# A change to a kernel

A Trainium2 kernel in raw Bass. Each change is traced through the code before it is run; then its result is given, and at the end why.

## The inputs

From the reference program:

~~~python
D_MODEL = 1024
BATCH = 1
SEQ = 128
DEPTH = 2
DEC_BATCH = 1
DEC_SEQ = 512
PAST_LEN = 256
GRID_W = 64
HEAD_DIM = 64
N_Q_HEADS = 8
N_KV_HEADS = 2
GQA_GROUP = N_Q_HEADS // N_KV_HEADS
ATTN_WIDTH = N_Q_HEADS * HEAD_DIM
KV_WIDTH = N_KV_HEADS * HEAD_DIM
CONV_WIDTH = D_MODEL // 2
CONV_K = 3
POOL_WIDTH = D_MODEL // 2
POOL_WINDOWS = (2, 4, 8, 16)
POOL_GROUP = POOL_WIDTH // len(POOL_WINDOWS)
MIX_WIDTH = CONV_WIDTH + ATTN_WIDTH
EVEN_IN = 3 * CONV_WIDTH + ATTN_WIDTH + 2 * KV_WIDTH
ODD_IN = ATTN_WIDTH + 2 * KV_WIDTH + POOL_WIDTH
EVEN_SPLITS = (CONV_WIDTH, 2 * CONV_WIDTH, 3 * CONV_WIDTH, 3 * CONV_WIDTH + ATTN_WIDTH, 3 * CONV_WIDTH + ATTN_WIDTH + KV_WIDTH)
ODD_SPLITS = (ATTN_WIDTH, ATTN_WIDTH + KV_WIDTH, ATTN_WIDTH + 2 * KV_WIDTH)
Q_BLOCK = 128
WINDOW = 128
D_FF = 2816
N_EXPERTS = 8
TOP_K = 2
D_FF_EXPERT = 1024
ROPE_THETA = 10000.0
EPS = 1e-6
N_EVEN = (DEPTH + 1) // 2
N_ODD = DEPTH // 2
kernel_name = 'hybrid_flow_prefix_trunk'
~~~

The reference program's inputs, by name, type and shape:

~~~text
x_prompt: float32 [1, 128, 1024]
x_sample: float32 [1, 512, 1024]
cache_k: float32 [1, 2, 2, 256, 64]
cache_v: float32 [1, 2, 2, 256, 64]
c: float32 [1, 1024]
c_ctx: float32 [1024]
norm1: float32 [2, 1024]
norm2: float32 [2, 1024]
w_mod: float32 [2, 1024, 6144]
b_mod: float32 [2, 6144]
ev_w_in: float32 [1, 1024, 2304]
ev_conv: float32 [1, 3, 512]
ev_q_norm: float32 [1, 64]
ev_k_norm: float32 [1, 64]
ev_w_out: float32 [1, 1024, 1024]
od_w_in: float32 [1, 1024, 1280]
od_q_norm: float32 [1, 64]
od_k_norm: float32 [1, 64]
od_sink: float32 [1, 8]
od_pool_w: float32 [1, 4, 128, 128]
od_pool_scale: float32 [1, 512]
od_w_out: float32 [1, 1024, 1024]
ffn_w1: float32 [1, 1024, 2816]
ffn_w3: float32 [1, 1024, 2816]
ffn_w2: float32 [1, 2816, 1024]
moe_router: float32 [1, 1024, 8]
moe_router_b: float32 [1, 8]
moe_w1: float32 [1, 8, 1024, 1024]
moe_w3: float32 [1, 8, 1024, 1024]
moe_w2: float32 [1, 8, 1024, 1024]
~~~

## The kernel

This version passes the check below. Parts that the changes do not touch are left out, as marked.

~~~python
from contextlib import ExitStack
import concourse.bass as bass
from concourse import mybir
F32 = mybir.dt.float32
F32R = mybir.dt.float32r
I32 = mybir.dt.int32
U32 = mybir.dt.uint32
ALU = mybir.AluOpType
ACT = mybir.ActivationFunctionType
AX = mybir.AxisListType.X
P = 128
D = 1024
KT = D // P
LAT, CTX = 512, 128
TOK = LAT + CTX
TT = TOK // P
HALF = TOK // 2
PAST = 256
HD = 64
# ... lines 20 to 43 left out
KEYS = PAST + TOK
KEY_TILES = KEYS // P
UNITS = 10
CTX_UNITS = 8
# ... lines 48 to 53 left out
T_ATT = (18, 144)
# ... lines 55 to 68 left out
O_ATT = (5, 20)
# ... lines 70 to 78 left out
    out, at = {}, 0
# ... lines 80 to 98 left out
def attn_tiles(layer, u):
# ... lines 100 to 102 left out
    for t in range((PAST + LAT) // P):
# ... lines 104 to 106 left out
        else:
            masks = {b + o: m for o, m in ((-1, 0), (1, 1)) if 0 <= b + o < 4}
            out.append((t, max(b - 1, 0), min(b + 2, 4), masks))
    return out
def build(nc, xT_d, kept_d, mixer_d, route_d, iota_d, slots0_d, cond_d, condT_d, wsh_d, wmod_d, ws_d, y_d, newk_d, newv_d, rows_d, slots_d, gates_d):
    with ExitStack() as ctx:
        def sb(name, shape, dt=F32, scope=ctx):
            return scope.enter_context(nc.sbuf_tensor(name, shape, dt))
        def sem(name):
            return ctx.enter_context(nc.semaphore(name))
# ... lines 117 to 130 left out
        def tA(c, n=TOK):
            return tmpA[:, c * PADW:c * PADW + n]
        def tB(c, n=TOK):
            return tmpB[:, c * PADW:c * PADW + n]
        with ExitStack() as r:
            mod_first = [sb("mod_first0", [P, 8, D], F32, r)]
            with ExitStack() as r2:
                mod_first.append(sb("mod_first1", [P, 8, D], F32, r2))
        with ExitStack() as r:
            h_hi = sb("h_hi", [P, KT, TOK], F32R, r)
            h_lo = sb("h_lo", [P, KT, TOK], F32R, r)
        with ExitStack() as r:
            h32 = sb("h32", [P, KT, TOK], F32, r)
        with ExitStack() as r:
            sb("h_again", [P, 2 * KT * TOK], F32, r)
            with ExitStack() as r2:
                mix_hi = sb("mix_hi", [P, KT, TOK], F32R, r2)
                mix_lo = sb("mix_lo", [P, KT, TOK], F32R, r2)
                q = sb("q", [P, 4, TOK], F32, r2)
# ... lines 150 to 155 stand in the diff
                z_rot = sb("z_rot", [P, 2, LAT], F32, r2)
                rstd_wide = sb("rstd_wide", [P, TOK], F32, r2)
                sb("gap1", [P, KT * TOK - 2 * LAT - TOK], F32, r2)
                dump = sb("dump", [P, D], F32, r2)
            with ExitStack() as r2:
                fh_hi = sb("fh_hi", [P, 8, TOK], F32R, r2)
                fh_lo = sb("fh_lo", [P, 8, TOK], F32R, r2)
            with ExitStack() as r2:
                tok = sb("tok", [P, TT, D], F32, r2)
                six = sb("six", [P, 6, D], F32, r2)
                with ExitStack() as r3:
                    e_hl = sb("e_hl", [P, 8, 2 * CAP], F32R, r3)
                route = sb("route", [P, NROUTE], F32, r2)
                rt = sb("rt", [P, 12, TT * NE], F32, r2)
                rc = sb("rc", [P, 6, 20], F32, r2)
                size = sb("size", [P, 5, NE], F32, r2)
# ... lines 172 to 181 left out
        with ExitStack() as r:
            keysA = [sb(f"keysA{i}", [P, KEYS], F32R, r) for i in range(2)]
            keysB = [sb(f"keysB{i}", [P, KEYS], F32R, r) for i in range(2)]
            vals = [sb(f"vals{i}", [P, KEY_TILES, P], F32, r) for i in range(2)]
            qA = [sb(f"qA{i}", [P, 512], F32R, r) for i in range(2)]
            qB = [sb(f"qB{i}", [P, 512], F32R, r) for i in range(2)]
            probs = [sb(f"probs{i}", [P, 512], F32, r) for i in range(3)]
            masks_r = sb("masks_r", [P, 2, P], F32R, r)
            ident_r = sb("ident_r", [P, P], F32R, r)
            spread = sb("spread", [P, 5 * P], F32, r)
            den_row = sb("den_row", [P, 2, P], F32, r)
# ... lines 193 to 205 left out
        rows, gate_rows, y = six[:, 0:2], six[:, 2:4], six[:, 4:6]
# ... lines 207 to 215 left out
        rowmax = sb("rowmax", [P, 2, 4])
# ... lines 217 to 231 left out
        pp = [ctx.enter_context(nc.psum_tensor(f"pp{i}", [P, 1024], F32)) for i in range(2)]
        pm = ctx.enter_context(nc.psum_tensor("pm", [P, 1024], F32))
        popr = ctx.enter_context(nc.psum_tensor("popr", [P, 1024], F32))
        po, prow = popr[:, 0:512], popr[:, 512:1024]
        kept_in, mixer_in, route_in, pool_moved = (sem(n) for n in ("kept_in", "mixer_in", "route_in", "pool_moved"))
        slab_in = [sem(f"slab_in{i}") for i in range(4)]
        mod_in = [sem(f"mod_in{i}") for i in range(2)]
        w_hi_done, w_lo_done = sem("w_hi_done"), sem("w_lo_done")
        mod_first_in = [sem(f"mod_first_in{i}") for i in range(4)]
        sh_in = [sem(f"sh_in{i}") for i in range(len(SHIFT_PARTS))]
        x_halves = [sem(f"x_half{i}") for i in range(2)]
        condT_in, root_turned, condT_ready, sh_done, sh_row, sh_turned = (sem(n) for n in ("condT_in", "root_turned", "condT_ready", "sh_done", "sh_row", "sh_turned"))
        cond_in, cond_ready, mod_used, mod_kept = (sem(n) for n in ("cond_in", "cond_ready", "mod_used", "mod_kept"))
        tile_done = sem("tile_done")
        tile_free = [sem(f"tile_free{i}") for i in range(2)]
        pm_done, pm_free, po_done, po_free = sem("pm_done"), sem("pm_free"), sem("po_done"), sem("po_free")
        sq_ready, sq_used, scaled, h_hi_done, h_ready = (sem(n) for n in ("sq_ready", "sq_used", "scaled", "h_hi_done", "h_ready"))
        prod_hi, prod_lo = sem("prod_hi"), sem("prod_lo")
        zsq_ready, sums_done, root_ready, rstd_ready, spread_done, rotated, k_hi_done = (sem(n) for n in (
            "zsq_ready", "sums_done", "root_ready", "rstd_ready", "spread_done", "rotated", "k_hi_done"))
        pooled, pool_hi, pads_zero = sem("pooled"), sem("pool_hi"), sem("pads_zero")
        pool_step, cached_ready, keys_ready, q_hi_done, q_lo_done, max_ready, max_turned, max_in, sink_in = (sem(n) for n in (
            "pool_step", "cached_ready", "keys_ready", "q_hi_done", "q_lo_done", "max_ready", "max_turned", "max_in", "sink_in"))
        scores_done, exp_done, values_done, inverse_done, out_ready, out_hi_done, out_kept = (sem(n) for n in (
# ... lines 256 to 262 stand in the diff
            sem(n) for n in ("onehot_ready", "from_found", "from_kept", "to_kept", "dve_step"))
        rows_in, rows_out, x_out, turned = (sem(n) for n in ("rows_in", "rows_out", "x_out", "turned"))
        slots_set, meta_ready, meta_out, slots_in = (sem(n) for n in ("slots_set", "meta_ready", "meta_out", "slots_in"))
        gates_out, gates_in, gates_ready = (sem(n) for n in ("gates_out", "gates_in", "gates_ready"))
        g_hi_done, out_done, y_kept, e_turned = (sem(n) for n in ("g_hi_done", "out_done", "y_kept", "e_turned"))
        copied, silu_done, gated = sem("copied"), sem("silu_done"), sem("gated")
        low_copied, low_added = sem("low_copied"), sem("low_added")
# ... lines 270 to 274 left out
        pieces = ((0, HALF, 0), (HALF, LAT, 0), (LAT, TOK, 1))
# ... lines 276 to 281 left out
        def half(n, it=0, step=0):
            return n // 2 + it * (step // 2)
        def taken(eng, t, it=0, step=0):
            eng.wait_ge(tile_free[t % 2], half(t, it, step) + 1)
# ... lines 286 to 320 left out
        def unit_rows(u):
            g = u % 2
            return slice(g * HD, g * HD + HD), slice((1 - g) * HD, (1 - g) * HD + HD)
        def unit_q(u, i):
            rows, _ = unit_rows(u)
            if u >= CTX_UNITS:
                return q[rows, :, LAT:TOK]
            return q[rows, bass.ds(i + u // 2, 1), 0:LAT].rearrange("p a (b n) -> p (a b) n", b=4)
        def unit_mix(buf, u, i):
            rows, _ = unit_rows(u)
            if u >= CTX_UNITS:
                return buf[rows, 0:4, LAT:TOK]
            return buf[rows, bass.ds(i + u // 2, 1), 0:LAT].rearrange("p a (b n) -> p (a b) n", b=4)
        def blocks(a):
# ... lines 335 to 346 stand in the diff
        def key_step(l, u, k=0):
            return STEPS * l + (6 * u + k if u <= CTX_UNITS else 6 * CTX_UNITS + u - CTX_UNITS + k)
        @block.sync
        def _(sp):
            sp.dma_start(kept[:], kept_d).then_inc(kept_in, 16)
            sp.dma_start(condT[:], condT_d).then_inc(condT_in, 16)
            def load_scale(b):
# ... lines 354 to 388 left out
            sp.wait_ge(tile_done, T_X)
# ... lines 390 to 416 left out
        def _(pool):
# ... lines 418 to 441 left out
            def attention(l):
                G = nc.gpsimd
                pool.wait_ge(tile_done, T_ATT[l])
                pool.wait_ge(mixer_in, 16)
                for g in range(2):
                    rows, others = unit_rows(g)
                    kc = mx("kc", l * PAST, PAST)[rows]
                    alone(G.tensor_copy(keysA[g][rows, 0:PAST], kc))
                    alone(G.tensor_tensor(keysA[g][others, 0:PAST], kc, keysA[g][rows, 0:PAST].bitcast(F32), ALU.subtract))
                    if g == 0:
                        if l == 1:
                            alone(G.tensor_copy(masks_r[:, 0], mx("mprev")))
                            alone(G.tensor_copy(masks_r[:, 1], mx("mnext")))
                        G.tensor_copy(ident_r[:], ident).then_inc(cached_ready, 1)
                    alone(G.tensor_copy(keysB[g][0:HD, 0:PAST], kc))
                    alone(G.memset(keysB[g][HD:HD + 1].bitcast(F32), -1.0))
                    alone(G.memset(vals[g][:, :, others], 1.0))
                    alone(G.tensor_copy(vals[g][:, 0:PAST // P, rows],
                                        mx("vc", l * PAST, PAST).rearrange("p (t n) -> p t n", n=P)[:, :, rows]))
                    alone(G.memset(den_row[HD:HD + 1, g, others], 1.0))
                    G.memset(den_row[HD:HD + 1, g, rows], 0.0).then_inc(out_kept, 1)
                    pool.wait_ge(out_kept, (UNITS + 2) * l + g + 1)
                pool.wait_ge(cached_ready, l + 1)
                def unit(u, nu, i):
                    n, out = UNITS * l + u + 1, blocks(att_out(u)[unit_rows(u)[0]])
                    pool.wait_ge(out_ready, i * 2 + n)
                    pool.wait_ge(out_kept, i * 2 + ((UNITS + 2) * l + u + 2))
                    G.tensor_copy(unit_mix(mix_hi, u, i), out).then_inc(out_hi_done, 1)
                    pool.wait_ge(out_hi_done, i * 2 + n)
                    G.tensor_tensor(unit_mix(mix_lo, u, i), out, unit_mix(mix_hi, u, i).bitcast(F32), ALU.subtract
                                    ).then_inc(out_kept, 1)
                units(pool, unit)
            load_mods(1, 9)
            attention(0)
            for n in range(4):
                load_mods(9 + n, 10 + n)
                squares(1, range(2 * n, min(2 * n + 2, KT - 1)))
            load_mods(13, (2 * NMOD - MOD_FIRST) // 2)
# ... lines 480 to 489 left out
            nc.gpsimd.tensor_tensor(modraw[1][:], modraw[1][:], modraw[0][:], ALU.subtract).then_inc(gates_ready, 1)
            attention(1)
            squares(3, range(KT - 1))
            pool.wait_ge(tile_done, T_OUT[1] + 8)
# ... lines 494 to 496 left out
            def take_turn():
                nc.gpsimd.tensor_tensor(turn[:], ident[:, 0:1], ident[:, 0:1], ALU.mult).then_inc(turned, 1)
# ... lines 499 to 502 left out
            def next_rows(j):
                pool.wait_ge(turned, j * 2 + 1)
                pool.wait_ge(tile_done, j * ITEM_TILES + T_W13)
# ... lines 506 to 544 left out
        def _(pe):
            mm = nc.tensor.matmul
            def tile_slot(t, it, step):
                if t >= 2 or step:
                    pe.wait_ge(tile_free[t % 2], half(t, it, step))
                return pp[t % 2]
# ... lines 551 to 663 left out
            def sums(l, n):
# ... lines 665 to 671 left out
                mm(po, mx("rot"), norm_row(n)[:, 0:LAT], start=True, stop=True).then_inc(po_done, 1)
            def spread_out(l, n):
                pe.wait_ge(rstd_ready, 5 * l + n + 1)
                pe.wait_ge(po_free, O_ROT[l] + n + 1)
# ... lines 676 to 679 left out
            def pool_product(g):
# ... lines 681 to 683 left out
                for a, b, x in pieces:
                    at = a + (8 if x == 0 else CTX0 - LAT)
                    last = mm(pm[:, at_bank(a, b)], mx("poolw", g * P, P), tB((g + 1) % 2, PADW)[:, at:at + b - a],
# ... lines 687 to 693 left out
                last.then_inc(pm_done, 1)
            def attention(l):
                pe.wait_ge(cached_ready, l + 1)
                pe.wait_ge(k_hi_done, 2 * l + 1)
                pe.wait_ge(keys_ready, 2 * l + 1)
                def max_scores(u, b, i):
                    if b == 0:
# ... lines 701 to 712 stand in the diff
                        pe.wait_ge(max_in, i * 2 + (UNITS * l + u))
                    for b in range(4):
                        last = mm(prow[0:1, b * P:(b + 1) * P], rowmax_r[:, u % 2, b:b + 1], ident_r[:], start=True, stop=True)
                    last.then_inc(max_turned, 1)
                def scores(u, k, i):
                    t, b0, b1, masks = attn_tiles(l, u)[k]
                    x = key_step(l, u, k)
                    at, keys = slice(b0 * P, b1 * P), slice(t * P, (t + 1) * P)
                    bank = pm[:, x % 2 * 512:x % 2 * 512 + 512]
                    if k >= 2:
# ... lines 723 to 732 stand in the diff
                def values(u, k, i):
# ... lines 734 to 760 stand in the diff
                    max_scores(0, b, 0)
                pe.wait_ge(rotated, 5 * l + 5)
                turn_max(0, 0)
                pe.wait_ge(pm_free, M_V[l] + 1)
                pe.wait_ge(key_rows_in, l + 1)
                pe.wait_ge(k_hi_done, 2 * l + 2)
# ... lines 767 to 772 stand in the diff
                else:
                    pe.wait_ge(pm_free, M_NORM[3])
                def attended(kt):
                    if kt == 0:
                        pe.wait_ge(out_kept, (UNITS + 2) * (l + 1))
                slab(S_OUT[l], T_OUT[l], mix_hi, mix_lo, ready=attended, order=(4, 5, 6, 7, 0, 1, 2, 3))
                for n in range(1, 4):
                    slab(S_OUT[l] + n, T_OUT[l] + 2 * n, mix_hi, mix_lo)
            def ffn():
                s, t, p = S_FFN, T_FFN, P_FFN
                for n, hidden in enumerate(FFN_PARTS):
                    if n == 0:
                        slab(s, t, h_hi, h_lo, ready=h_written(1))
                        slab(s + 1, t + 2, h_hi, h_lo)
                    with pe.Fori(int(n == 0), hidden // 2) as i:
# ... lines 788 to 795 left out
            def routing():
# ... lines 797 to 803 left out
                def token_major(t):
# ... lines 805 to 807 left out
                    last.then_inc(tile_done, 1)
# ... lines 809 to 824 left out
            def residual_rows():
                for t in range(TT):
# ... lines 827 to 829 left out
                    last.then_inc(tile_done, 1)
            def experts():
# ... lines 832 to 837 left out
                def gather(j, x, t):
# ... lines 839 to 844 left out
                    last.then_inc(tile_done, 1)
                def gather_small(j, x, t):
# ... lines 847 to 850 left out
                    last.then_inc(tile_done, 1)
                def small_item(j, last):
                    def hidden(i, w):
# ... lines 854 to 862 left out
                        ins.then_inc(tile_done, 2)
# ... lines 864 to 896 left out
                def large_item(j):
                    for c in range(8):
                        for m in range(2):
# ... lines 900 to 910 left out
                            for kt in range(KT):
                                a = (slice(None), kt, slice(m * P, m * P + P))
                                both = g_hl[:, kt].rearrange("p x n -> p (x n)")
# ... lines 914 to 922 left out
                    for n in range(4):
# ... lines 924 to 927 left out
                        for sl, (s0, m) in enumerate(SLOT_TILES):
                            if n >= 2:
                                pe.wait_ge(y_kept, j * 8 + (2 * n - 3 + sl))
                            for f in range(8):
# ... lines 932 to 937 left out
                                else:
                                    both = e_hl[:, f, s0:s0 + P]
# ... lines 940 to 967 left out
        def _(act):
# ... lines 969 to 1010 left out
            def copy_tile(t, dst):
                act.wait_ge(tile_done, t + 1)
                A(two(dst), banks(pp[t % 2]), ACT.Copy).then_inc(tile_free[t % 2], 1)
            def project_in(l):
                s, t = S_IN[l], T_IN[l]
                if l == 1:
                    act.wait_ge(pads_zero, 2)
                    for n in range(2):
                        if n:
                            hi(s + 1)
                        for c in range(2):
# ... lines 1022 to 1024 left out
                            act.wait_ge(tile_done, t + c + 1)
# ... lines 1026 to 1028 left out
                            ins.then_inc(tile_free[(t + c) % 2], 1)
                        s, t = s + 1, t + 2
                else:
                    for n in range(2):
# ... lines 1033 to 1037 left out
                        for c in range(2):
                            taken(act, t + 4 + c)
                            A(mix_hi[:, 4 + 2 * n + c], tB(c), ACT.Copy).then_inc(prod_hi, 1)
# ... lines 1041 to 1062 left out
            def keep_norm_tile(l, n):
                t = norm_tile(l, n)
                act.wait_ge(tile_done, t + 1)
                if n >= 2:
                    act.wait_ge(sums_done, 5 * l + n - 1)
                A(two(z_sq[:, n % 2]), banks(pp[t % 2]), ACT.Square, scale=HD ** -0.5).then_inc(zsq_ready, 1)
                A(two(norm_row(n)), banks(pp[t % 2]), ACT.Copy, scale=kp("gain", 2 * l + (n == 2), 1)).then_inc(tile_free[t % 2], 1)
            def square_root(l, n):
                act.wait_ge(sums_done, 5 * l + n + 1)
                A(root[:].rearrange("p t h -> p (t h)"), prow[:, 0:2 * TT], ACT.Sqrt, bias=eps[:]).then_inc(root_ready, 1)
            def pool_hi_part(g):
                act.wait_ge(pm_done, M_POOL + g + 1)
                A(two(mix_hi[:, 4 + g]), banks(pm), ACT.Copy, scale=kp("pscale", g, 1)).then_inc(pool_hi, 1)
            def qk_norm(l):
                act.wait_ge(tile_done, T_ATT[l])
                act.wait_ge(rotated, 5 * l + 3)
                def key_hi(g):
                    rows, _ = unit_rows(g)
                    A(keysA[g][rows, PAST:KEYS], k[rows], ACT.Copy).then_inc(k_hi_done, 1)
                key_hi(0)
                q_hi(l, 0, 0)
                key_hi(1)
                for g in range(2):
                    last = A(keysB[g][0:HD, PAST:KEYS], k[unit_rows(g)[0]], ACT.Copy)
                last.then_inc(key_rows_in, 1)
                act.wait_ge(pm_done, M_V[l] + 1)
                for g in range(2):
                    rows, _ = unit_rows(g)
                    last = A(vals[g][:, PAST // P:, rows], pm[:, 0:TOK].rearrange("p (t n) -> p t n", n=P)[:, :, rows], ACT.Copy)
                last.then_inc(pm_free, 1)
                act.dma_start(newk_d[l], k[:, LAT:TOK]).then_inc(kv_out, 16)
                taken(act, T_IN[l] + 2 * S_QKV[l] + 5)
# ... lines 1095 to 1106 stand in the diff
                        for b in range(parts):
                            at = slice(b * 512 // parts, (b + 1) * 512 // parts)
                            last = A(tA(u % 2, 512)[HD:HD + 1, at], row[:, at].bitcast(F32), ACT.Exp,
                                     bias=sinkcur[HD:HD + 1, u % 2, b:b + 1], scale=-SCALE)
                        last.then_inc(sink_in, 1)
                def exps(u, k, i):
                    _, b0, b1, _ = attn_tiles(l, u)[k]
                    x = key_step(l, u, k)
                    act.wait_ge(scores_done, i * 12 + (x + 1))
                    if x >= 3 and k >= 3:
                        act.wait_ge(values_done, i * 12 + (x - 2))
                    A(probs[x % 3][:, b0 * P:b1 * P], pm[:, x % 2 * 512 + b0 * P:x % 2 * 512 + b1 * P], ACT.Exp, scale=SCALE
                      ).then_inc(exp_done, 1)
                def unit(u, nu, i):
                    for k in range(len(attn_tiles(l, u))):
# ... lines 1122 to 1136 stand in the diff
                    if S_OUT[l] + n + 1 < S_MOE:
                        hi(S_OUT[l] + n + 1)
                    squares(2 * l + 1, 2 * n - 2, 2 * n - 1)
            def ffn():
                act.wait_ge(kv_out, 32)
                s, t, p = S_FFN, T_FFN, P_FFN
                for hidden in FFN_PARTS:
                    hi(s + 1)
                    with act.Fori(0, hidden // 2) as i:
                        for c in range(2):
                            act.wait_ge(tile_done, i * 4 + (t + c + 1))
                            A(two(tA(c)), banks(pp[(t + c) % 2]), ACT.Silu).then_inc(tile_free[(t + c) % 2], 1)
                        hi(s + 2, i, 2, 4)
                        for c in range(2):
                            taken(act, t + 2 + c, i, 4)
                            A(fh_hi[:, bass.ds(i * 2 + c, 1)], tB(c).unsqueeze(1), ACT.Copy).then_inc(prod_hi, 1)
# ... lines 1153 to 1159 left out
            def routing():
                act.wait_ge(pm_done, M_LOGIT + 1)
                A(two(tB(1))[0:NE], banks(pm)[0:NE], ACT.Copy).then_inc(pm_free, 1)
                for t in range(TT):
                    act.wait_ge(tile_done, T_TOK + t + 1)
                    A(tok[:, t], pp[(T_TOK + t) % 2][:, :], ACT.Copy).then_inc(tile_free[(T_TOK + t) % 2], 1)
# ... lines 1166 to 1168 left out
                for t in range(TT):
                    act.wait_ge(tile_done, T_X + t + 1)
                    A(x_rows[:, t], pp[(T_X + t) % 2][:, :], ACT.Copy).then_inc(tile_free[(T_X + t) % 2], 1)
            def hi_item(j, c):
# ... lines 1173 to 1175 left out
                A(w_hi[c0 % 3][:], raw[c0 % 4][:], ACT.Copy).then_inc(w_hi_done, 1)
            def experts():
                def turned(x, t, j):
                    act.wait_ge(tile_done, j * ITEM_TILES + (t + 1))
                    A(gathered_view(0, x), gather_banks(pp[t % 2]), ACT.Copy).then_inc(g_hi_done, 1)
                def small_item(j, last):
                    def hidden_hi(i):
                        act.wait_ge(e_turned, j * 4 + (i + 1))
                        A(e_hi[:, 2 * i:2 * i + 2, 0:SMALL], turned_bank(i).rearrange("p (m n) -> p m n", m=2), ACT.Copy).then_inc(prod_hi, 2)
                    for i in range(4):
                        t = T_W13 + 4 * i
                        if i:
                            act.wait_ge(tile_done, j * ITEM_TILES + t)
# ... lines 1189 to 1191 left out
                        act.wait_ge(tile_done, j * ITEM_TILES + (t + 2))
                        hi_item(j, 2 * i + 3)
                        A(tA(i % 2, SLAB), pp[0][:, 0:SLAB], ACT.Silu).then_inc(tile_free[0], 2)
                    hidden_hi(2)
                    for n in range(4):
                        if n < 2 or not last:
                            if n:
                                act.wait_ge(out_done, j * 8 + 2 * n)
                            else:
                                act.wait_ge(tile_done, j * ITEM_TILES + T_W13 + 16)
# ... lines 1202 to 1209 left out
                def large_item(j):
                    A(tok_root[:], zero[:], ACT.Silu)
                    for i in range(4):
                        t = T_W13 + 4 * i
                        if i:
                            act.wait_ge(tile_done, j * ITEM_TILES + t)
                            hi_item(j, 2 * i + 2)
                        for m in range(2):
                            if i:
                                act.wait_ge(gated, j * 8 + (2 * i + m - 1))
                            act.wait_ge(tile_done, j * ITEM_TILES + (t + m + 1))
                            A(tA(m, CAP), hidden_parts(0, m)[1], ACT.Copy).then_inc(copied, 1)
                        for m in range(2):
                            act.wait_ge(tile_free[m], half(t + m, j, ITEM_TILES) + 1)
                            A(tA(m, CAP), tA(m, CAP), ACT.Silu).then_inc(silu_done, 1)
                        if i:
                            for m in range(2):
                                A(e_hi[:, 2 * i - 2 + m], tB(m, CAP), ACT.Copy).then_inc(prod_hi, 1)
# ... lines 1228 to 1281 left out
        def _(dve):
# ... lines 1283 to 1356 left out
            def conv(n):
# ... lines 1358 to 1369 left out
                for c in range(2):
# ... lines 1371 to 1377 left out
                    dve.wait_ge(tile_done, t + 4 + c + 1)
                    V.tensor_tensor(two(tB(c)), banks(pp[(t + c) % 2]), two(y), ALU.mult).then_inc(tile_free[(t + c) % 2], 1)
                for c in range(2):
                    g = 2 * n + c
                    dve.wait_ge(prod_hi, g + 1)
                    V.tensor_tensor(mix_lo[:, 4 + g], tB(c), mix_hi[:, 4 + g].bitcast(F32), ALU.subtract).then_inc(prod_lo, 1)
            def pool_tile(g):
# ... lines 1385 to 1399 left out
                V.scalar_tensor_tensor(out[:, 8:CTX0 + CTX], src[:, 8:CTX0 + CTX], 1.0 / w, x[:, 8:CTX0 + CTX], ALU.mult,
                                       ALU.subtract).then_inc(pooled, 1)
            def pool_lo(g):
                dve.wait_ge(pool_hi, g + 1)
                V.scalar_tensor_tensor(two(mix_lo[:, 4 + g]), banks(pm), kp("pscale", g, 1), two(mix_hi[:, 4 + g].bitcast(F32)),
                                       ALU.mult, ALU.subtract).then_inc(pm_free, 1)
            def project_in(l):
# ... lines 1407 to 1423 left out
                V.memset(tA(0, PADW), 0.0).then_inc(pads_zero, 1)
                V.memset(tA(1, PADW), 0.0).then_inc(pads_zero, 1)
# ... lines 1426 to 1442 left out
            def rotate(l, n):
# ... lines 1444 to 1446 left out
                V.tensor_copy(rstd_wide[:].rearrange("p (x n) -> p x n", n=HD),
                              rstd[:].rearrange("p t h -> p (t h)").unsqueeze(2).to_broadcast([P, 2 * TT, HD])).then_inc(rstd_ready, 1)
                dve.wait_ge(po_done, 5 * l + n + 1)
                V.tensor_tensor(b, po, mx("sin"), ALU.mult).then_inc(po_free, 1)
# ... lines 1451 to 1453 left out
                V.tensor_tensor(z[:, 0:LAT], a, po, ALU.mult)
                V.tensor_tensor(z[:, LAT:TOK], z[:, LAT:TOK], prow[:, P:2 * P], ALU.mult).then_inc(rotated, 1)
            def key_lo(l, g):
                rows, others = unit_rows(g)
                dve.wait_ge(k_hi_done, 2 * l + g + 1)
                V.tensor_tensor(keysA[g][others, PAST:KEYS], k[rows], keysA[g][rows, PAST:KEYS].bitcast(F32), ALU.subtract
                                ).then_inc(keys_ready, 1)
            def qk_norm(l):
                t = T_ATT[l] - 1
                dve.wait_ge(tile_done, t + 1)
                V.tensor_copy(two(v[:]), banks(pp[t % 2])).then_inc(tile_free[t % 2], 1)
                key_lo(l, 0)
            def attention(l):
                dve.wait_ge(rotated, 5 * l + 5)
# ... lines 1468 to 1474 stand in the diff
                        t = T_ATT[l] + 4 * u + b
# ... lines 1476 to 1481 stand in the diff
                    if l == 0:
                        V.tensor_copy(rowmax_r[:, u % 2], rowmax[:, u % 2]).then_inc(max_ready, 1)
                        return
                    own, scaled_own = (a[:, head(u, i)] for a in (kp("sink"), sink8))
                    if u < CTX_UNITS:
                        own, scaled_own = own.to_broadcast([P, 4]), scaled_own.to_broadcast([P, 4])
                    V.tensor_copy(sinkcur[:, u % 2], own)
                    V.tensor_tensor(rowmax_r[:, u % 2], rowmax[:, u % 2], scaled_own, ALU.max).then_inc(max_ready, 1)
                def out(u, i):
                    rows, others = unit_rows(u)
                    dve.wait_ge(po_free, i * 2 + (O_ATT[l] + u + 1))
                    V.reciprocal(spread[rows, 0:512], att_out(u)[others]).then_inc(inverse_done, 1)
                    dve.wait_ge(inverse_done, i * 2 + (UNITS * l + u + 1))
                    V.tensor_tensor(att_out(u)[rows], att_out(u)[rows], spread[rows, 0:512], ALU.mult).then_inc(out_ready, 1)
                def prepare(u, i):
                    q_lo(u, i)
                    maxima(u, i)
                    keep_maxima(u, i)
                prepare(0, 0)
                key_lo(l, 1)
                for u in (1, 2):
                    prepare(u, 0)
                with dve.Fori(0, 2) as i:
# ... lines 1505 to 1514 stand in the diff
                    last = V.scalar_tensor_tensor(xT[:, d, a:b], pp[t % 2][:, at_bank(a, b)], modv[:, gate + d, x:x + 1], xT[:, d, a:b],
                                                  ALU.mult, ALU.add)
                last.then_inc(tile_free[t % 2], 1)
            def project_out(l):
                dve.wait_ge(po_free, O_ATT[l] + UNITS)
                for n in range(4):
# ... lines 1521 to 1527 left out
            def ffn():
                s, t, p, m = S_FFN, T_FFN, P_FFN, 40
                for part, hidden in enumerate(FFN_PARTS):
                    spare = 1 if part == 0 else 2
                    with dve.Fori(0, hidden // 2) as i:
# ... lines 1533 to 1536 left out
                        for c in range(2):
                            taken(dve, t + c, i, 4)
                            dve.wait_ge(tile_done, i * 4 + (t + 2 + c + 1))
                            V.tensor_tensor(two(tB(c)), banks(pp[(t + c) % 2]), two(tA(c)), ALU.mult).then_inc(tile_free[(t + c) % 2], 1)
                        for c in range(2):
                            dve.wait_ge(prod_hi, i * 2 + (p + c + 1))
                            at = (slice(None), bass.ds(i * 2 + c, 1))
                            V.tensor_tensor(fh_lo[at], tB(c).unsqueeze(1), fh_hi[at].bitcast(F32), ALU.subtract).then_inc(prod_lo, 1)
# ... lines 1545 to 1554 left out
            def lo_item(j, c):
                c0 = c % ITEM_SLABS
                dve.wait_ge(w_hi_done, slabs_done(j, c))
                V.tensor_tensor(w_lo[c0 % 3][:], raw[c0 % 4][:], w_hi[c0 % 3][:].bitcast(F32), ALU.subtract).then_inc(w_lo_done, 1)
            def routing():
                def row(i):
# ... lines 1561 to 1589 left out
                V.tensor_tensor(col(4), col(1), col(0), ALU.subtract).then_inc(gap_ready, 1)
                V.tensor_tensor(row(11), row(2), row(3), ALU.add).then_inc(mask_ready, 1)
# ... lines 1592 to 1787 left out
def shape_constants():
# ... lines 1789 to 1800 left out
    rows = np.repeat(np.arange(LAT // 64, dtype=f), 64)
# ... lines 1802 to 1833 left out
def lay_out(x):
# ... lines 1835 to 1856 left out
    at = 0
# ... lines 1858 to 1878 left out
    def rows(a):
# ... lines 1880 to 1916 left out
~~~

## The check

Each version is built for the chip and then run in the instruction-level simulator with its race detector on. The run must end, and the outputs must be finite and agree with the reference within bounds. A version can fail by a data race, a semaphore race, a deadlock, NaN or inf, wrong values, a read of memory that it has not written, or a refusal by the build. The simulator fills memory that was never written with NaN and refuses most reads of bytes that still belong to an earlier tile.

## Change 1, to the kernel above

~~~diff
--- before.py
+++ after.py
@@ -150,6 +150,11 @@
                 k = sb("k", [P, TOK], F32, r2)
                 v = sb("v", [P, TOK], F32, r2)
             with ExitStack() as r2:
+                sb("under_k", [P, 2 * KT * TOK + 4 * TOK], F32, r2)
+                q_over_k = sb("q_over_k", [P, LAT], F32R, r2)
+                sb("k_rest", [P, CTX], F32, r2)
+                q_over_v = sb("q_over_v", [P, LAT], F32R, r2)
+            with ExitStack() as r2:
                 z_sq = sb("z_sq", [P, 2, TOK], F32, r2)
                 dump_in = sb("dump_in", [P, D], F32, r2)
                 sb("gap0", [P, KT * TOK - 2 * TOK - D], F32, r2)
@@ -256,7 +261,7 @@
             "scores_done", "exp_done", "values_done", "inverse_done", "out_ready", "out_hi_done", "out_kept"))
         kv_out = sem("kv_out")
         gap_ready, gap_exp, mask_ready, routed = (sem(n) for n in ("gap_ready", "gap_exp", "mask_ready", "routed"))
-        key_rows_in = sem("key_rows_in")
+        key_rows_in, dens_in = sem("key_rows_in"), sem("dens_in")
         eps_set = sem("eps_set")
         tok_rstd_wide, tok_rstd_out = sem("tok_rstd_wide"), sem("tok_rstd_out")
         onehot_ready, from_found, from_kept, to_kept, dve_step = (
@@ -335,12 +340,18 @@
             return a.rearrange("p (b n) -> p b n", b=4)
         def att_out(u):
             return tB(u % 2, 512)
+        def q_top(u):
+            return q_over_k[:] if u == UNITS - 1 else qA[u % 2][:]
+        def q_low(u):
+            return q_over_v[:] if u == UNITS - 1 else qB[u % 2][:]
+        def values_bank(u):
+            return prow if u == UNITS - 1 else po
         def units(eng, unit):
             with eng.Fori(0, 3) as i:
                 unit(0, 1, i)
                 unit(1, 2, i)
-            for u in range(6, UNITS):
-                unit(u, u + 1 if u + 1 < UNITS else None, 0)
+            unit(6, 7, 0)
+            unit(7, None, 0)
         def head(u, i):
             g = u % 2
             return slice(4 * g, 4 * g + 4) if u >= CTX_UNITS else bass.ds(i + (4 * g + u // 2), 1)
@@ -701,12 +712,20 @@
                         pe.wait_ge(q_hi_done, i * 4 + 2 * (UNITS * l + u + 1))
                     out, at = tile_slot(T_ATT[l] + 4 * u + b, i, 8), 0
                     for k0, n, mask in attn_blocks(l, u)[b]:
-                        last = mm(out[:, at:at + n], qA[u % 2][:, b * P:(b + 1) * P], keysA[u % 2][:, k0:k0 + n],
+                        last = mm(out[:, at:at + n], q_top(u)[:, b * P:(b + 1) * P], keysA[u % 2][:, k0:k0 + n],
                                   start=True, stop=mask is None)
                         if mask is not None:
                             last = mm(out[:, at:at + n], ident_r[:], masks_r[:, mask], start=False, stop=True)
                         at += n
                     last.then_inc(tile_done, 1)
+                def max_context(u):
+                    pe.wait_ge(q_hi_done, 2 * (UNITS * l + u + 1))
+                    t = T_ATT[l] + 4 * u + (u - CTX_UNITS)
+                    out = tile_slot(t, 0, 0)
+                    for b in range(4):
+                        last = mm(out[:, b * P:(b + 1) * P], q_top(u)[:, b * P:(b + 1) * P], keysA[u % 2][:, PAST + LAT:KEYS],
+                                  start=True, stop=True)
+                    last.then_inc(tile_done, 4)
                 def turn_max(u, i):
                     pe.wait_ge(max_ready, i * 2 + (UNITS * l + u + 1))
                     if l or u:
@@ -723,10 +742,10 @@
                         pe.wait_ge(exp_done, i * 12 + (x - 1))
                     if k == 0:
                         pe.wait_ge(q_lo_done, i * 2 + (UNITS * l + u + 1))
-                    mm(bank[:, at], keysA[u % 2][:, keys], qA[u % 2][:, at], start=True, stop=False)
+                    mm(bank[:, at], keysA[u % 2][:, keys], q_top(u)[:, at], start=True, stop=False)
                     if k == 0:
                         pe.wait_ge(max_in, i * 2 + (UNITS * l + u + 1))
-                    last = mm(bank[:, at], keysB[u % 2][0:HD + 1, keys], qB[u % 2][0:HD + 1, at], start=False, stop=not masks)
+                    last = mm(bank[:, at], keysB[u % 2][0:HD + 1, keys], q_low(u)[0:HD + 1, at], start=False, stop=not masks)
                     for n, (b, m) in enumerate(masks.items()):
                         last = mm(bank[:, b * P:(b + 1) * P], ident_r[:], masks_r[:, m], start=False, stop=n == len(masks) - 1)
                     last.then_inc(scores_done, 1)
@@ -734,27 +753,40 @@
                     tiles = attn_tiles(l, u)
                     t, b0, b1, _ = tiles[k]
                     x = key_step(l, u, k)
+                    out = values_bank(u)
                     if k == 0:
-                        pe.wait_ge(po_free, i * 2 + (O_ATT[l] + u))
+                        if u < UNITS - 1:
+                            pe.wait_ge(po_free, i * 2 + (O_ATT[l] + u))
                         if l == 1:
                             pe.wait_ge(sink_in, i * 2 + (u + 1))
-                            mm(po, den_row[HD:HD + 1, u % 2], tA(u % 2, 512)[HD:HD + 1], start=True, stop=False)
+                            mm(out, den_row[HD:HD + 1, u % 2], tA(u % 2, 512)[HD:HD + 1], start=True, stop=False)
                     pe.wait_ge(exp_done, i * 12 + (x + 1))
                     at = slice(b0 * P, b1 * P)
-                    mm(po[:, at], vals[u % 2][:, t], probs[x % 3][:, at], start=k == 0 and l == 0, stop=k == len(tiles) - 1
+                    mm(out[:, at], vals[u % 2][:, t], probs[x % 3][:, at], start=k == 0 and l == 0, stop=k == len(tiles) - 1
                        ).then_inc(values_done, 1)
                 def unit(u, nu, i):
                     n = len(attn_tiles(l, u))
-                    for k in range(max(n, 5)):
-                        if k < n:
-                            scores(u, k, i)
-                            if k:
-                                values(u, k - 1, i)
+                    for k in range(n):
+                        scores(u, k, i)
+                        if k:
+                            values(u, k - 1, i)
                         if nu is not None and 1 <= k <= 4:
                             max_scores(nu, k - 1, i)
+                        if nu is None and k == 1:
+                            max_context(CTX_UNITS)
+                        if nu is None and k == 4:
+                            max_context(CTX_UNITS + 1)
+                            turn_max(CTX_UNITS, 0)
                     if nu is not None:
                         turn_max(nu, i)
                     values(u, n - 1, i)
+                    if nu is None:
+                        turn_max(CTX_UNITS + 1, 0)
+                def context():
+                    for u in (CTX_UNITS, CTX_UNITS + 1):
+                        scores(u, 0, 0)
+                    for u in (CTX_UNITS, CTX_UNITS + 1):
+                        values(u, 0, 0)
                 for b in range(4):
                     if b == 2:
                         turn_values(l)
@@ -767,6 +799,7 @@
                 pe.wait_ge(keys_ready, 2 * l + 2)
                 pe.wait_ge(out_kept, (UNITS + 2) * l + 2)
                 units(pe, unit)
+                context()
             def project_out(l):
                 if l == 0:
                     pe.wait_ge(prod_lo, P_FFN)
@@ -1095,12 +1128,16 @@
                 act.dma_start(newv_d[l], v[:, LAT:TOK]).then_inc(kv_out, 16)
             def q_hi(l, u, i):
                 for half_rows in (slice(0, HD), slice(HD, P)):
-                    A(blocks(qA[u % 2][half_rows]), unit_q(u, i), ACT.Copy).then_inc(q_hi_done, 1)
+                    A(blocks(q_top(u)[half_rows]), unit_q(u, i), ACT.Copy).then_inc(q_hi_done, 1)
             def attention(l):
                 def max_row(u, i):
                     act.wait_ge(max_turned, i * 2 + (UNITS * l + u + 1))
-                    row = qB[u % 2][HD:HD + 1]
+                    row = q_low(u)[HD:HD + 1]
                     A(row, prow[0:1, :], ACT.Copy).then_inc(max_in, 1)
+                    if l == 1 and u != CTX_UNITS:
+                        sink_row(u, i)
+                def sink_row(u, i):
+                    row = q_low(u)[HD:HD + 1]
                     if l == 1:
                         act.wait_ge(max_in, i * 2 + (UNITS * l + u + 1))
                         parts = 4 if u >= CTX_UNITS else 1
@@ -1122,15 +1159,36 @@
                         exps(u, k, i)
                         if nu is not None and k == 0:
                             q_hi(l, nu, i)
+                        if nu is None and k in (0, 2):
+                            q_hi(l, CTX_UNITS + k // 2, 0)
+                        if nu is None and k == 4:
+                            max_row(CTX_UNITS, 0)
                     if nu is not None:
                         max_row(nu, i)
+                    else:
+                        sink_row(CTX_UNITS, 0)
+                        max_row(CTX_UNITS + 1, 0)
                     last = key_step(l, u, len(attn_tiles(l, u)) - 1)
                     act.wait_ge(values_done, i * 12 + (last + 1))
                     act.wait_ge(out_kept, i * 2 + ((UNITS + 2) * l + u + 1))
                     A(att_out(u), po, ACT.Copy).then_inc(po_free, 1)
+                def context():
+                    for u in (CTX_UNITS, CTX_UNITS + 1):
+                        exps(u, 0, 0)
+                    act.wait_ge(out_kept, (UNITS + 2) * l + CTX_UNITS + 1)
+                    for u in (CTX_UNITS, CTX_UNITS + 1):
+                        rows, others = unit_rows(u)
+                        act.wait_ge(values_done, key_step(l, u) + 1)
+                        A(probs[2][rows], values_bank(u)[others], ACT.Copy).then_inc(dens_in, 1)
+                    for u in (CTX_UNITS, CTX_UNITS + 1):
+                        rows, others = unit_rows(u)
+                        A(att_out(CTX_UNITS)[rows], values_bank(u)[rows], ACT.Copy).then_inc(po_free, 1)
+                    act.wait_ge(out_ready, UNITS * (l + 1))
+                    A(mix_hi[:, 0:4, LAT:TOK], blocks(att_out(CTX_UNITS)), ACT.Copy).then_inc(out_hi_done, 2)
                 max_row(0, 0)
                 act.wait_ge(rotated, 5 * l + 5)
                 units(act, unit)
+                context()
             def project_out(l):
                 hi(S_OUT[l] + 1)
                 for n in range(1, 4):
@@ -1468,7 +1526,7 @@
                 def q_lo(u, i):
                     rows, _ = unit_rows(u)
                     dve.wait_ge(q_hi_done, i * 4 + 2 * (UNITS * l + u + 1))
-                    V.tensor_tensor(blocks(qB[u % 2][0:HD]), unit_q(u, i), blocks(qA[u % 2][rows]).bitcast(F32), ALU.subtract
+                    V.tensor_tensor(blocks(q_low(u)[0:HD]), unit_q(u, i), blocks(q_top(u)[rows]).bitcast(F32), ALU.subtract
                                     ).then_inc(q_lo_done, 1)
                 def maxima(u, i):
                     for b in range(4):
@@ -1476,6 +1534,11 @@
                         n = sum(x[1] for x in attn_blocks(l, u)[b])
                         dve.wait_ge(tile_done, i * 8 + (t + 1))
                         V.tensor_reduce(rowmax[:, u % 2, b:b + 1], pp[t % 2][:, 0:n], AX, ALU.max).then_inc(tile_free[t % 2], 1)
+                def maxima_context(u):
+                    out = pp[(u - CTX_UNITS) % 2][:, 0:512].rearrange("p (b n) -> p b n", b=4)
+                    dve.wait_ge(tile_done, T_ATT[l] + 4 * u + 4)
+                    for x in range(2):
+                        V.tensor_reduce(rowmax[:, u % 2, 2 * x:2 * x + 2], out[:, 2 * x:2 * x + 2], AX, ALU.max).then_inc(tile_free[x], 2)
                 def keep_maxima(u, i):
                     for b in (2, 3):
                         taken(dve, T_ATT[l] + 4 * u + b, i, 8)
@@ -1505,10 +1568,26 @@
                     for u in range(2):
                         out(u, i)
                         prepare(u + 3, i)
-                for u in range(4, UNITS):
-                    out(u, 0)
-                    if u + 3 < UNITS:
-                        prepare(u + 3, 0)
+                out(4, 0)
+                prepare(7, 0)
+                out(5, 0)
+                out(6, 0)
+                for u in (CTX_UNITS, CTX_UNITS + 1):
+                    maxima_context(u)
+                    keep_maxima(u, 0)
+                    q_lo(u, 0)
+                out(7, 0)
+                n = UNITS * (l + 1)
+                dve.wait_ge(out_ready, n - 2)
+                dve.wait_ge(dens_in, 2 * l + 2)
+                V.reciprocal(spread[:, 0:512], probs[2][:]).then_inc(inverse_done, 2)
+                dve.wait_ge(inverse_done, n)
+                dve.wait_ge(po_free, O_ATT[l] + UNITS)
+                both = att_out(CTX_UNITS)
+                V.tensor_tensor(both, both, spread[:, 0:512], ALU.mult).then_inc(out_ready, 2)
+                dve.wait_ge(out_hi_done, n)
+                V.tensor_tensor(mix_lo[:, 0:4, LAT:TOK], blocks(both), mix_hi[:, 0:4, LAT:TOK].bitcast(F32), ALU.subtract
+                                ).then_inc(out_kept, 2)
             def add_tile(t, d, gate, it=0, tstep=0, dyn=None):
                 dve.wait_ge(tile_done, it * tstep + (t + 1))
                 for a, b, x in pieces:
~~~

### Trace

1. Hunks in order.
 - SBUF scope: `q_over_k` and `q_over_v` placed over `k` and `v`.
 - Semaphore `dens_in` added.
 - `q_top`, `q_low` and `values_bank` added; `units` stops at unit 7.
 - PE: `max_context`, values through `values_bank`, new interleaving in `unit`, `context()`.
 - ACT: `sink_row` split from `max_row`; `context()` writes `probs[2]`, `att_out(8)`, `mix_hi[:, 0:4, LAT:TOK]`; increments `dens_in`, `po_free`, `out_hi_done` (+2).
 - DVE: `maxima_context`, a joint reciprocal and multiply, `mix_lo`; increments `out_ready` (+2), `out_kept` (+2).
 - Pool code is unedited, but its `units` loop now ends at unit 7.

2. Overlays. `mix_hi` and `mix_lo` take 2·KT·TOK columns and `q` takes 4·TOK, so `under_k` ends where `k` starts. `q_over_k` covers `k[:, 0:LAT]`; `k_rest` takes CTX, so `q_over_v` covers `v[:, 0:LAT]`. The output DMAs read only `k[:, LAT:TOK]` and `v[:, LAT:TOK]`. Could `k` still be read when `q_hi(l, 9, 0)` writes? After `rotate`, its readers are ACT itself and DVE's `key_lo`; PE waits for `keys_ready` 2l+2 before the units, and ACT's unit 7 waits follow PE's scores. For `v`, ACT waited for `pm_done` of the turned values. Both close. All names are written before reading: halves by `q_hi`, rows 0:64 by `q_lo`, row 64 by `max_row`.

3. Context maxima, l=0, T=18. Unit 8: t=50, `pp[0]`, waits `tile_free[0]` ≥ 25, which is 9 + 16 from the unit maxima. It adds 4 to `tile_done`, reaching 54; DVE waits for 18+32+4=54. Two reductions add 2 to each `tile_free`, giving 27. Unit 9: t=18+36+1=55, `pp[1]`, waits for 55//2=27. `keep_maxima(8)` waits for 52//2+1=27. Does the first reduction's increment release `pp[0]` too soon? Its next writer needs 29, reached only after unit 9's reductions. The counts agree.

4. Can the new interleaving deadlock? ACT unit 7: exps 0, `q_hi(8)`; exps 2, `q_hi(9)`; exps 4, `max_row(8)`. PE does `max_context(8)` after scores 1, and `max_context(9)` plus `turn_max(8)` at k=4, after scores 4. DVE does `out(6)` before `maxima_context`; that needs `po_free` of unit 6, which ACT gives before unit 7. `out(7)` is placed after both context maxima, so it does not hold them. `turn_max(9)` waits for `max_in` of 8, which ACT posts without needing values 5 of unit 7. No cycle appears.

5. PSUM. `values(9)` writes `prow`, the bank that `turn_max(9)` filled and `max_row(9)` reads. `values_bank(9)` has no `po_free` wait. What orders it? `scores(9, 0)` waits for `max_in` of unit 9 on the same PE queue before the values are issued. ACT's later reads wait for `values_done`. `values(8)` still waits for `po_free` of unit 7. While ACT reads `po`, PE writes `prow`, another bank. The Trainium skill's collision rule is by bank and quadrant, so this is clear.

6. `probs[2]`. With ten units the steps are 48 for l=0 units 0–7, then x=48 and 49; if a layer has 50 steps, l=1 uses x=98 and 99, so slot 98 % 3 = 2 is unit 8's own probabilities. Is it overwritten early? ACT waits `key_step(l, 8) + 1`, so `values(8)` is finished, and unit 9 uses another slot. In l=0, slot 2 was x=47, already waited for at the end of unit 7. Closed; the two row halves fill all 128 partitions, and DVE waits for `dens_in` 2l+2.

7. Sink rows, l=1. `sink_row(8)` overwrites `tA(0)`, last read by `values(6, 0)`, which ACT's unit 6 end waited for. `sink_row(9)` overwrites `tA(1)`, read by `values(7, 0)`; `max_row(9)` waits for `max_turned`, issued on PE after `values(7)`, and the skill's TensorE page states that matmuls complete in program order. `sinkcur` is rewritten only after maxima that follow ACT's `q_hi` on the queue. Clear.

8. Output semaphores. `out_hi_done` was incremented by Pool alone. Now Pool gives 8 per layer and ACT gives one +2. Pool at l=0, u=7: n=8; `pool.wait_ge(out_ready, 8)`, `pool.wait_ge(out_kept, 9)`, `tensor_copy` into `unit_mix(mix_hi, 7, 0)` with +1, then `pool.wait_ge(out_hi_done, 8)`, then the subtraction that reads `mix_hi`. Before that copy completes the value is 7. Can ACT's +2 arrive then, making 9?

9. What precedes ACT's +2? `act.wait_ge(out_kept, 12l + 9)`: for l=0 that is two setup increments plus units 0 to 6, so it covers unit 6 but not unit 7. Then `act.wait_ge(out_ready, 10)`. The last two of those come from DVE, whose waits are `out_ready` 8 (its own `out(7)`), `dens_in` 2, `inverse_done` 10 and `po_free` 5+10=15. All are posted by DVE or ACT. None is an increment from Pool for unit 7.

10. So Pool may be anywhere from the `out_ready` wait to the middle of the unit 7 copy when ACT completes its context copy. The value 7+2=9 satisfies Pool's ≥ 8 without the copy being complete. Does Pool's program order protect the read? The Trainium skill's GPSIMD page says consecutive Pool instructions are not a barrier between cores, and a semaphore wait is the ordering needed. Unit 7's input rows g=1 are 64:128, and the output is on the same rows; per-core locality may soften the damage, but the wait itself can be met by a different engine's increment. In l=1 the same holds at 18 against 17+2.

11. Does any other wait order ACT after Pool? DVE's `dve.wait_ge(out_hi_done, 10)` comes after ACT's instruction and is no predecessor. It does need all increments, 8+2, so that wait is sound.

12. `out_kept` also has two incrementers: Pool's unit 7 +1 and DVE's +2, unordered. Its later waiter, `attended`, needs 12 = 2+8+2, the full total. Pool's own wait of 9 and ACT's wait of 9 precede DVE's +2, because DVE needs Pool's eighth copy and ACT's +2 first. That one closes.

13. Forecast. Space, banks, counts and data reuse close. The open place is Pool's `out_hi_done` ≥ 8 for unit 7, which ACT's new `.then_inc(out_hi_done, 2)` can meet, with no ordering between the two engines. Simulated timing may put ACT later by a reciprocal and a multiply, but a detector that goes by ordering should report the semaphore. A semaphore race is the expected first failure.

Verdict before the run: it fails with a semaphore race (chance of passing: 17 in 100).

### Result

The version failed with a semaphore race.

~~~text
SemaphoreRace: Activation (I-7287) increments semaphore 171:out_hi_done from 8 to 10 and is not ordered after Pool (I-519)'s wait for it >= 8, which can be met by Pool (I-517) (incremented it to 8) and also by this update: on hardware the wait may pass after either.
~~~

## Trying a fix

Steps 8 to 10 found this. For l=0, I-519 is Pool's unit 7 wait for `out_hi_done` >= 8, I-517 its counted copy, and I-7287 ACT's joint `mix_hi` copy adding 2. Neither ordering protects that update; Pool's following `out_kept` increment can supply it.

~~~diff
--- before.py
+++ after.py
@@ -1185,4 +1185,5 @@
                         A(att_out(CTX_UNITS)[rows], values_bank(u)[rows], ACT.Copy).then_inc(po_free, 1)
                     act.wait_ge(out_ready, UNITS * (l + 1))
+                    act.wait_ge(out_kept, (UNITS + 2) * l + CTX_UNITS + 2)
                     A(mix_hi[:, 0:4, LAT:TOK], blocks(att_out(CTX_UNITS)), ACT.Copy).then_inc(out_hi_done, 2)
                 max_row(0, 0)
~~~

Pool posts 10 in layer 0 and 22 in layer 1 only after its unit 7 wait and subtraction, so ACT's +2 now follows both. Pool needs `out(7)` but not this ACT copy, so no cycle appears. DVE adds its 2 to `out_kept` only after `out_hi_done` reaches its full total, hence after the new wait. The remaining risk is a later fault hidden by this one, chiefly in layer 1's sink rows or in `project_out`. Chance of passing: 82 in 100.

The patched version passed the check.

The pass confirms that the order closes the reported race, and nothing further was reported in either layer; it was not run on a chip. The fault is cured with more order than needed: ACT's context copy now also waits for Pool's unit 7 subtraction, although the two write disjoint columns. A wait on `out_hi_done` for `UNITS * l + CTX_UNITS` would, by the ordering rule, ask only for the copy, but no run tested it. No part of the change is given up, only that overlap.

## Why change 1 failed

For a wait for at least a count, an increment that it did not count, but by which it can also be met in place of a counted one, must be ordered after the wait, or after the increments that it counted. That the simulated run took the intended order does not help. Before the change Pool alone incremented `out_hi_done`, for all ten units, and waited for each count before its next increment.

Chip harm is unclear. An early pass would lift the wait between copy and subtraction, but both work on rows 64:128 from the same start partition, hence the same Q7 cores. The Trainium skill's GPSIMD page warns about a different core's writes.

The trace in hindsight. Steps 8 to 10 decided it. Step 6 rests on `STEPS`, which is left out, and says so by its condition. The patched version leaves the overlays, the context maxima, the `prow` values and the `probs[2]` reuse as the change wrote them, and it passes, so the run found no fault where steps 2 to 7 looked. Step 12's finding on `out_kept` still fits: DVE's update also comes after the wait that the patch adds, because DVE first needs ACT's `out_hi_done` increment.

To carry over. When work moves to another engine but keeps its old completion semaphore, check for each wait on that semaphore whether the new engine's increment can reach the threshold before the intended one, and whether anything orders it after that wait or after the increments that the wait counts.
